# A change to a kernel

A Trainium2 kernel in raw Bass. Each change is traced through the code before it is run; then its result is given, and at the end why.

## The inputs

From the reference program:

~~~python
D_MODEL = 1024
BATCH = 1
SEQ = 512
DEPTH = 1
DEC_BATCH = 8
DEC_SEQ = 1
PAST_LEN = 1024
PAGE_SIZE = 128
N_META = 16
N_HEADS = 8
HEAD_DIM = 64
ATTN_WIDTH = N_HEADS * HEAD_DIM
N_IDX_HEADS = 8
IDX_DIM = 64
TOPK_MAX = 256
N_BUCKETS = 32
MAX_DISTANCE = 128
POOL_WINDOWS = (2, 4, 8, 16)
POOL_GROUPS = 4
POOL_WIDTH = D_MODEL // 2
POOL_GROUP_DIM = POOL_WIDTH // POOL_GROUPS
POOL_STATE = 15
N_EXPERTS = 32
TOP_EXPERTS = 4
D_EXPERT = D_MODEL
SWIGLU_LIMIT = 7.0
SWIGLU_ALPHA = 1.702
MOE_BLOCK = 64
Q_BLOCK = 128
EPS = 1e-6
SEG_WIDTHS = (ATTN_WIDTH, ATTN_WIDTH, ATTN_WIDTH, N_IDX_HEADS * IDX_DIM, IDX_DIM, N_IDX_HEADS, POOL_WIDTH, D_MODEL, D_MODEL)
IN_WIDTH = sum(SEG_WIDTHS)
kernel_name = 'dsa_pool_moe_hybrid_step'
_drawn_inputs = setup_inputs
def setup_inputs(seed: int = 0) -> dict:
    key = jax.random.key(seed)
    ks = jax.random.split(key, 24)
    f32 = jnp.float32
    n_pages = PAST_LEN // PAGE_SIZE
    n_used = DEC_BATCH * n_pages
    n_pool = n_used + n_used // 4
    def nrm(k, shape, scale):
        return jax.random.normal(k, shape, f32) * scale
    return {
        'x_prompt': nrm(ks[0], (BATCH, SEQ, D_MODEL), 1.0),
        'x_sample': nrm(ks[1], (DEC_BATCH, DEC_SEQ, D_MODEL), 1.0),
        'cache_k': nrm(ks[2], (DEPTH, n_pool, PAGE_SIZE, N_HEADS, HEAD_DIM), 1.0),
        'cache_v': nrm(ks[3], (DEPTH, n_pool, PAGE_SIZE, N_HEADS, HEAD_DIM), 1.0),
        'cache_kidx': nrm(ks[4], (DEPTH, n_pool, PAGE_SIZE, IDX_DIM), 1.0),
        'state_pool': nrm(ks[5], (DEPTH, DEC_BATCH, POOL_STATE, POOL_WIDTH), 1.0),
        'page_table': jax.random.permutation(ks[6], n_pool)[:n_used].reshape(DEC_BATCH, n_pages).astype(jnp.int32),
        'meta_tokens': nrm(ks[7], (N_META, D_MODEL), 1.0),
        'rel_bias': nrm(ks[8], (N_BUCKETS, N_HEADS), 0.5),
        'g_mix': 1.0 + nrm(ks[9], (DEPTH, D_MODEL), 0.05),
        'w_in': nrm(ks[10], (DEPTH, D_MODEL, IN_WIDTH), D_MODEL ** -0.5),
        'w_pool_mix': nrm(ks[11], (DEPTH, POOL_GROUPS, POOL_GROUP_DIM, POOL_GROUP_DIM), POOL_GROUP_DIM ** -0.5),
        'pool_scale': 1.0 + nrm(ks[12], (DEPTH, POOL_WIDTH), 0.05),
        'w_br_attn': nrm(ks[13], (DEPTH, ATTN_WIDTH, D_MODEL), ATTN_WIDTH ** -0.5),
        'w_br_pool': nrm(ks[14], (DEPTH, POOL_WIDTH, D_MODEL), POOL_WIDTH ** -0.5),
        'w_out': nrm(ks[15], (DEPTH, D_MODEL, D_MODEL), D_MODEL ** -0.5),
        'g_ffn': 1.0 + nrm(ks[16], (DEPTH, D_MODEL), 0.05),
        'w_router': nrm(ks[17], (DEPTH, D_MODEL, N_EXPERTS), D_MODEL ** -0.5),
        'b_router': nrm(ks[18], (DEPTH, N_EXPERTS), 0.01),
        'w_gate_up': nrm(ks[19], (DEPTH, N_EXPERTS, D_MODEL, 2 * D_EXPERT), D_MODEL ** -0.5),
        'b_gate_up': nrm(ks[20], (DEPTH, N_EXPERTS, 2 * D_EXPERT), 0.01),
        'w_down': nrm(ks[21], (DEPTH, N_EXPERTS, D_EXPERT, D_MODEL), D_EXPERT ** -0.5),
        'b_down': nrm(ks[22], (DEPTH, N_EXPERTS, D_MODEL), 0.01),
        'g_final': 1.0 + nrm(ks[23], (D_MODEL,), 0.05),
    }
def setup_inputs(seed=0):
    import zlib
    import numpy as np
    out = dict(_drawn_inputs(seed))
    spreads = {}
    factors = {'b_gate_up': 8.0, 'b_down': 8.0}
    for name, (base, spread) in spreads.items():
        noise = np.random.default_rng([zlib.crc32(name.encode()), seed]).standard_normal(out[name].shape)
        drawn = base * np.exp(spread * noise) if base else spread * noise
        out[name] = jnp.asarray(drawn.astype(out[name].dtype))
    for name, factor in factors.items():
        out[name] = (out[name] * factor).astype(out[name].dtype)
    return out
~~~

## The kernel

This version passes the check below. Parts that the changes do not touch are left out, as marked.

~~~python
from contextlib import ExitStack
import concourse.bass as bass
import numpy as np
from concourse import mybir
F32 = mybir.dt.float32
BF16 = mybir.dt.bfloat16
I32 = mybir.dt.int32
U32 = mybir.dt.uint32
ALU = mybir.AluOpType
ACT = mybir.ActivationFunctionType
AX = mybir.AxisListType
POOL = mybir.EngineType.Pool
SP = mybir.EngineType.SP
P = 128
D = 1024
KD = D // P
META, SEQ, NS = 16, 512, 8
NP_ = META + SEQ
NT = NP_ + NS
HALF = NT // 2
NQ = NT - META
HQ = NQ // 2
NTILE = 5
TAIL = NT - 4 * P
QT = SEQ // P
H, HD = 8, 64
AW = H * HD
PAGE, NPAGE, NPOOL = 128, 8, 80
PAST = PAGE * NPAGE
KEYS_S = PAST + 1
TOPK_P = min(256, SEQ // 4)
TOPK_S = min(256, KEYS_S // 4)
NB = 32
PG = 4
NE, TOPE = 32, 4
CAP = 96
SLOTS = 128
GRP = 32
PASSES = -(-NQ // CAP)
SELS = NE + 1
ROUNDS = 3
SEG = 512
STRIP = 640
OUT = -1.0e30
NONCAUSAL = -3.0e38
TAKEN = -3.3e38
EPS = 1e-6
PAD = 16
RING = 4096
KEYS = [META + P * (t + 1) for t in range(QT)]
TROWS = [P, P, P, P, NS]
SCORE_AT = {3: 0, 2: 528, 1: 928, 0: 1200}
SCORE_W = 1344
C_ID, C_TRI, C_IOTA, C_EXP, C_TOK, C_TRASH, C_RCNT, C_WSEL, C_VALID, C_SELG, C_G32, C_SELM, C_H8, C_W = \
    0, 128, 256, 352, 384, 389, 390, 454, 462, 463, 527, 655, 659, 667
def build_step(nc, xT, xnat, consts, g_mix, w_mt, w_v, w_mix, pool_scale, w_bra, w_brp, w_out,
# ... lines 57 to 60 left out
    with ctx:
        def sb(name, shape, dt=F32):
            return ctx.enter_context(nc.sbuf_tensor(name, shape, dt))
        def sem(name):
            return ctx.enter_context(nc.semaphore(name))
        def dram(name, shape, dt=F32):
            return nc.dram_tensor(name, shape, dt).ap()
# ... lines 68 to 70 left out
        W6 = sb("weight_ring", [P, 6 * RING])
        X1 = sb("region_x1", [P, KD * NT])
        X2 = sb("region_x2", [P, KD * NT])
        KI = sb("region_ki", [P, NT])
        WR = sb("region_w", [P, 4 * 1024])
# ... lines 76 to 92 left out
        with ExitStack() as early:
            HR, QK, QI, VN = [early.enter_context(nc.sbuf_tensor(name, [P, n], F32)) for name, n in
                              (("region_h", KD * NT), ("region_qk", 8 * NT), ("region_qi", 4 * NT), ("region_v", NTILE * AW))]
        XR = sb("region_experts", [P, 2176 + 7 * SEG + KD * CAP])
# ... lines 97 to 102 left out
        def rows_of(t):
            return slice(META + P * t, META + P * t + TROWS[t])
        def part(region, at, *shape):
            n = int(np.prod(shape))
            v = region[:, at:at + n]
            names = "abcd"[:len(shape)]
            if len(shape) == 1:
                return v
            return v.rearrange(f"p ({' '.join(names)}) -> p {' '.join(names)}", **dict(zip(names[1:], shape[1:])))
        def slot(n):
            return n * RING
        ident = cst[:, C_ID:C_ID + P]
# ... lines 115 to 147 left out
        pt_m = [part(W6, slot(2) + 2048 + P * n, P) for n in range(2)]
# ... lines 149 to 153 left out
        lg2 = [part(W6, slot(5) + 1056 * n, 1056) for n in range(2)]
# ... lines 155 to 172 left out
        def xn(t):
            return part(QK, D * t, D) if t < 4 else part(VN, 0, D)
        def hf(t):
            return part(X2, D * t, D) if t < 4 else part(VN, D, D)
# ... lines 177 to 207 left out
        def small(at, n=1):
            return smalls[:, at:at + n]
# ... lines 210 to 217 left out
        rsum = small(149, 40)
        rms = small(189, 5)
        rms2 = small(194, 5)
        eps_t = small(200)
        sum4 = small(201, 5)
        gcol = [small(206 + n) for n in range(2)]
        spare = small(208)
        unused = [small(209 + n) for n in range(2)]
        top_v = part(WR, 3936, NTILE, 8)
        top_i = part(WR, 3976, NTILE, 8).bitcast(U32)
        PS = ctx.enter_context(nc.psum_tensor("PS", [P, 8, 512], F32))
        PSF = PS[:, :, :].rearrange("p a b -> p (a b)")
        def bank(n, w=512, at=0):
            return PSF[:, 512 * n + at:512 * n + at + w]
        PB = [PS[:, 0:2, :], PS[:, 2:4, :]]
        GB = [PS[:, 2 * n:2 * n + 2, :] for n in range(4)]
        AB = [PSF[:, 4 * 512:6 * 512], PSF[:, 6 * 512:8 * 512]]
        SB_ = [PSF[:, 0:1024], PSF[:, 6 * 512:8 * 512]]
        PTB = [bank(2), bank(3)]
        RX = bank(1)
        SS = PS[:, 4:6, :]
        PTM = [bank(5, P)] + [bank(7, P, P)] * (QT - 1)
        L_g = [bank(4, 256), bank(5, 256)]
        L_n = [bank(6, 1)[0:32], bank(7, 1)[0:32]]
        O_g = [bank(5), bank(6)]
        AO = [bank(4), bank(5)]
        names = """Lqk_done acc_done acc_init actT_ready act_full act_taken all_added ao_scaled ao_taken
        as_ready attn_s_done b_mult b_rows_in b_wide_done bd_in bias_in biased causal_done clamp_done
        cmp_ready cnt_ready cst_in dots_ready down_done dve_step dve_taken eps_set exp_done exps_done fin_gb
        fin_rs fin_sq fin_y back_ready gT_done gT_turned g_ready gate_picked gated gb_ready gcol_set gmix_in gx_ready
        hTe_ready h_done hfT_ready hfT_taken hf_done idx_kept idx_ready kidx_in kinew_set kvu late_in lgp_done lgs_done
        log_taken m_done m_ready mask_done mb_done mb_ready mq_done mxT_ready nmax_s og_ready om_done ones_set
        out_done po_step pool_done  pool_pad proj_done psT_ready ps_norm pt_ready ptm_taken pt_taken ptz_done
        pv_pair rank_ready relu_done rms_set round_done router_ready row_ms rsumT_ready rsum_set s_ready
        sel_ready sidx_taken sig_done slot5_set slot_ready slots_moved small_in smask_done sq_done sq_sum
        ss_ready stT_in strip_in sums_ready may turned unused_done up_full vm_in v_parts vnew_in vtail_out wblk_done
        wcol_in wiT_in wi_out wo0_in wo1_in wv_in xg_done xn_in xt_ready y_ready y_rest zero_late zero_rows zi_set
        zq_done zq_zero ztmp_in""".split()
        S = {n: sem(n) for n in names}
        w_full = [sem(f"w_full{n}") for n in range(4)]
        kv_full = [sem(f"kv_full{n}") for n in range(2)]
        r_full = [sem(f"ring_full{n}") for n in range(7)]
        gath = [sem(f"gathered{n}") for n in range(2)]
# ... lines 261 to 263 left out
        J_QI, J_KI, J_WI, J_K, J_Q, J_P, J_V, J_MIX, J_GATE = 0, 4, 5, 6, 10, 14, 18, 23, 27
        zq_v = zq[:, 0:1032].rearrange("p (c x) -> p c x", x=258)
        J_A, J_WO = 51, 59
        RANK = 1 + 2 * ((J_WO + 1) % 2)
        N_MT = 17
        ITEMS = N_MT + 3 * KD + KD
        def job_of(n):
            if n < 5:
                return J_QI + n
            if n < N_MT:
                return J_K + n - 5
            return J_GATE + n - N_MT if n < N_MT + 3 * KD else J_A + n - N_MT - 3 * KD
        DOTS = [(t, h) for t in (3, 2, 1, 0) for h in range(H)]
        ORDER = (3, 0, 1, 2)
        WO_ORDER = (0, 1, 2, 4, 3)
        HEADS = [(t, h) for t in ORDER for h in range(H)]
        def link(eng, ins, name, count):
            count[0] += 1
            ins.then_inc(S[name], 1)
            eng.wait_ge(S[name], count[0])
        block = ctx.enter_context(nc.Block())
        @block.sync
        def _(sp):
            def item(n):
                if n >= 4:
                    sp.wait_ge(S["proj_done"], job_of(n - 4) + 1)
                if n < N_MT:
                    src, w = w_mt[n], 1024
                elif n < N_MT + 3 * KD:
                    d, k = divmod(n - N_MT, 3)
                    src, w = ((w_mt[N_MT + 2 * d], 1024), (w_brp[d], 512), (w_mt[N_MT + 2 * d + 1], 1024))[k]
                else:
                    src, w = w_bra[n - N_MT - 3 * KD], 512
                sp.dma_start(wring[:, n % 4, 0:w], src).then_inc(w_full[n % 4], 16)
            def pages(n):
                if n >= 2:
                    sp.wait_ge(S["kvu"], n - 1)
                cache = cache_kT if n < NS else cache_v
                b = n % NS
                _, found = nc.values_load_multi_w_load_instructions(pt_sb[0:1, NPAGE * b:NPAGE * b + NPAGE], [SP], min_val=0, max_val=NPOOL - 1)
                for j, page in enumerate(found):
                    sp.dma_start(kv[n % 2][:, j, :], cache[bass.ds(page, 1)].rearrange("a p x -> (a p) x")).then_inc(kv_full[n % 2], 16)
# ... lines 306 to 327 left out
            for n in range(9, 12):
                item(n)
            sp.wait_ge(S["dots_ready"], len(DOTS))
            sp.wait_ge(S["zi_set"], 16 * 16)
            sp.dma_start(o_state, state[:, 1:, :]).then_inc(S["out_done"], 16)
            pages(0)
            pages(1)
            for n in range(12, N_MT):
                item(n)
            sp.wait_ge(S["dots_ready"], len(DOTS) + 1)
            sp.dma_start(bias_sb, bias_s).then_inc(S["bias_in"], 16)
            for n in range(2, NS + 2):
# ... lines 340 to 361 left out
            def ring_load(c, e):
                if c < 4:
                    src = w_gu[bass.ds(e, 1), c].rearrange("a p x -> (a p) x")
                else:
                    src = w_down[bass.ds(e, 1), c - 4].rearrange("a p x -> (a p) x")
                sp.dma_start(W6[:, slot(c):slot(c + 1)], src).then_inc(r_full[c], 16)
            def second_load(e, u):
                src = w_gu[bass.ds(e, 1), 1].rearrange("a p x -> (a p) x")
                sp.dma_start(W7[:, :] if u else W6[:, slot(1):slot(2)], src).then_inc(r_full[6 if u else 1], 16)
            def bias_load(e):
                sp.dma_start(b_rows[0:P:GRP, :], b_gu[bass.ds(e, 1)].rearrange("a j x -> (a j) x")).then_inc(S["b_rows_in"], 16)
            sp.wait_ge(S["kvu"], 2 * NS)
            sp.dma_start(wo[0], w_out[0]).then_inc(S["wo0_in"], 16)
            sp.dma_start(wo[1], w_out[1]).then_inc(S["wo1_in"], 16)
            sp.wait_ge(S["ao_scaled"], QT + 1)
            for n in range(N_MT + 4 + 3 * KD, ITEMS):
                item(n)
# ... lines 379 to 413 left out
            def experts(b, first):
                with sp.Fori(first, NE // 2) as i:
                    for u in range(2):
                        load(b, i * 2 + u, u)
# ... lines 418 to 435 left out
        def _(po):
# ... lines 437 to 473 left out
            def diagonal(t):
                return score[:, SCORE_AT[t] + META + P * t:SCORE_AT[t] + KEYS[t]]
# ... lines 476 to 509 left out
            def add_mask(i):
                t, h = HEADS[i]
                w = KEYS[t]
                back = 512 - META - P * t
                po.tensor_tensor(mb[i % 2][:, 0:w], score[:, SCORE_AT[t]:SCORE_AT[t] + w], strip[:, h, back:back + w], ALU.add)\
                    .then_inc(S["mb_done"], 1)
                po.wait_ge(S["mb_done"], i + 1)
            for d in range(KD):
                if d == KD - 1:
                    po.wait_ge(S["og_ready"], 2)
                    po.wait_ge(S["mask_done"], QT)
                    link(po, po.affine_select(out=diagonal(0), in_=diagonal(0), compare_op=ALU.is_ge, fill=OUT, base=0,
                                              pattern=[[-1, P]], channel_multiplier=1), "po_step", n)
# ... lines 523 to 541 left out
            def gather(b, e, u):
                po.wait_ge(S["idx_ready"], b * SELS + e + 1)
                po.sem_inc(S["may"], 1)
                po.indirect_dma_start(xg[u][:, :], None, h_rows, bass.IndirectOffsetOnAxis(ap=idx_i[u][:, :], axis=0),
                                      bounds_check=NQ - 1, oob_is_err=False)\
                    .then_inc(gath[u], 16)
# ... lines 548 to 562 left out
            def experts(b, first=False):
                gather(b, 0, 0)
                with po.Fori(0, NE // 2 - 1 if first else NE // 2) as i:
                    pair(b, i, first)
                if not first:
                    po.wait_ge(scat[1], (b * (NE // 2) + NE // 2) * 16)
            def last_pair():
                pair(0, NE // 2 - 1, True, True)
# ... lines 571 to 581 left out
        def _(act):
            def take(j, dst, src, func=ACT.Copy, scale=1.0):
                act.wait_ge(S["proj_done"], j + 1)
                return nc.scalar.activation(dst, src, func, scale=scale)
            def wide(j):
                return PB[j % 2][:, :, 0:HALF]
            def wide_q(j):
                return PB[j % 2][:, :, 0:HQ]
            def halves(ap):
                return ap.rearrange("p (a b) -> p a b", a=2)
# ... lines 592 to 601 left out
            act.activation(halves(kiT[0:64]), wide(J_KI)[0:64], ACT.Copy)
            act.activation(halves(kiT[64:P]), wide(J_KI)[0:64], ACT.Copy).then_inc(S["act_taken"], 1)
            act.wait_ge(S["proj_done"], J_WI + 1)
            nc.scalar.activation(wi_nat[:, 0:4, :], PB[J_WI % 2][:, 0, 0:32].rearrange("p (t h) -> p t h", h=H), ACT.Copy)
            nc.scalar.activation(wi_nat[0:NS, 4, :], PB[J_WI % 2][0:NS, 0, 32:40], ACT.Copy).then_inc(S["act_taken"], 1)
            for i, (t, h) in enumerate(DOTS):
                act.wait_ge(S["dots_ready"], i + 1)
                if i >= 2:
                    act.wait_ge(S["acc_done"], i - 1)
                act.activation(relu_p[i % 2][:, 0:KEYS[t]], AB[i % 2][:, 0:KEYS[t]], ACT.Relu)\
                    .then_inc(S["relu_done"], 1)
                if i % 8 == 1 and i > 8:
                    c = i // 8 - 1
                    take(J_K + c, halves(kT[:, c, :]), wide(J_K + c)).then_inc(S["act_taken"], 1)
            take(J_K + 3, halves(kT[:, 3, :]), wide(J_K + 3)).then_inc(S["act_taken"], 1)
            act.wait_ge(S["dots_ready"], len(DOTS) + 1)
            act.activation(relu_s, PSF[:, 4 * 512:4 * 512 + KEYS_S], ACT.Relu).then_inc(S["relu_done"], 1)
            for c in range(4):
# ... lines 620 to 622 left out
            for hp in range(2):
                for g in range(2):
                    act.activation(zq_v[64 * hp:64 * hp + 64, :, 128 * g + hp:128 * g + hp + 121:40],
                                   qT[64 * hp:64 * hp + 64, :, NP_ + 4 * g:NP_ + 4 * g + 4], ACT.Copy).then_inc(S["zq_done"], 1)
            act.wait_ge(S["pool_pad"], 1)
            for g in range(PG):
# ... lines 629 to 632 left out
            for q in range(3):
                act.activation(vN[0:TAIL, 4, P * q:P * q + P], PB[(J_V + 4) % 2][32 * q:32 * q + TAIL, 0, 0:P], ACT.Copy)
            act.activation(vN[0:TAIL, 4, 3 * P:AW], PB[(J_V + 4) % 2][96:96 + TAIL, 0, 0:P], ACT.Copy).then_inc(S["act_taken"], 1)
            for g in range(PG):
                act.wait_ge(S["small_in"], 80)
                take(J_MIX + g, halves(pT[:, g, PAD + META:]), wide_q(J_MIX + g), scale=psc_sb[:, g:g + 1]).then_inc(S["act_taken"], 1)
            act.wait_ge(S["acc_done"], len(DOTS))
            act.wait_ge(S["sidx_taken"], 1)
            act.wait_ge(S["pool_done"], PG)
            for d in range(KD):
                j = J_GATE + 3 * d
                take(j, halves(sbb[:, d, META:NT]), wide_q(j), ACT.Sigmoid).then_inc(S["act_taken"], 1)
                if d == 0:
                    act.wait_ge(S["out_done"], 16 * 4)
                else:
                    act.wait_ge(S["b_mult"], d)
                act.wait_ge(S["proj_done"], j + 2)
                nc.scalar.activation(halves(btmp[:, META:NT]), wide_q(j + 1), ACT.Copy).then_inc(S["act_taken"], 1)
                take(j + 2, halves(sga[:, d, META:NT]), wide_q(j + 2), ACT.Sigmoid).then_inc(S["act_taken"], 1)
                if d == 0:
                    act.wait_ge(S["nmax_s"], 1)
                    for g in range(2):
                        act.activation(lg_s[:, g, :], lg_s[:, g, :], ACT.Exp, bias=nmx2[:, g:g + 1], accum_out=es2[:, g:g + 1])\
                            .then_inc(S["exps_done"], 1)
            def pt_out(i):
                t = HEADS[i][0]
                act.wait_ge(S["pt_ready"], i + 1)
                if i >= 4:
                    act.wait_ge(S["pv_pair"], i // 2 - 1)
                full = (t + 1) * P
                act.activation(pt[i % 4][:, 0:full], PTB[i % 2][:, 0:full], ACT.Copy).then_inc(S["pt_taken"], 1)
                if i % H == H - 1:
                    n = i // H
                    if n >= 2:
                        act.wait_ge(S["pv_pair"], 4 * n - 4)
                    act.activation(pt_m[n % 2], PTM[n], ACT.Copy).then_inc(S["ptm_taken"], 1)
            def ao_out(n):
                act.wait_ge(S["pv_pair"], 4 * n + 4)
                act.activation(attnT[:, :, rows_of(ORDER[n])], AO[n % 2].rearrange("p (c r) -> p c r", c=4), ACT.Copy)\
                    .then_inc(S["ao_taken"], 1)
            for i, (t, h) in enumerate(HEADS):
                w = KEYS[t]
                act.wait_ge(S["lgp_done"], i + 1)
                act.activation(lg[i % 4][:, 0:w], lg[i % 4][:, 0:w], ACT.Exp, bias=nmax[:, i:i + 1], scale=-1.0,
                               accum_out=esum[:, i:i + 1]).then_inc(S["exp_done"], 1)
                if i >= 2:
                    pt_out(i - 2)
                if h == 3 and i > H:
                    ao_out(i // H - 1)
            pt_out(len(HEADS) - 2)
            pt_out(len(HEADS) - 1)
            ao_out(QT - 1)
            def hfT_out(n):
                r = TROWS[WO_ORDER[n]]
                act.wait_ge(S["hfT_ready"], n + 1)
                if n >= 2:
                    act.wait_ge(S["router_ready"], n - 1)
                act.activation(hfT[n % 2][:, :, 0:r], PSF[:, 3072:3072 + KD * r].rearrange("p (k r) -> p k r", k=KD),
                               ACT.Copy).then_inc(S["hfT_taken"], 1)
            for n, t in enumerate(WO_ORDER):
                r = TROWS[t]
# ... lines 694 to 705 left out
            def hTe_out(n):
                act.wait_ge(S["xt_ready"], n)
                act.activation(hTe[0].rearrange("p (a k) s -> p a (k s)", a=2), PS[:, 5:7, 0:4 * CAP], ACT.Copy).then_inc(S["hTe_ready"], 1)
            tA = bank(7).rearrange("p (k s) -> p k s", k=4)
            def pair(b, i, first=False, last=False):
                for u in range(2):
# ... lines 712 to 715 left out
                    act.wait_ge(S["turned"], ne * 2 + 1)
                    act.activation(actT[:, 0:4, :], tA[:, :, 0:CAP], ACT.Copy)
                    act.activation(actT[:, 4:8, 64:CAP], tA[:, :, CAP:SLOTS], ACT.Copy).then_inc(S["actT_ready"], 1)
                    act.wait_ge(S["clamp_done"], ne * 2 + 2)
                    act.activation(sg_t[1][0:64], gate_t[1][0:64], ACT.Sigmoid, scale=1.702).then_inc(S["sig_done"], 1)
                    if last and u == 1:
                        act.activation(warm, eps_t, ACT.Sqrt)
                    act.wait_ge(S["turned"], ne * 2 + 2)
                    act.activation(actT[:, 4:8, 0:64], tA[:, :, 0:64], ACT.Copy).then_inc(S["actT_ready"], 1)
                    if last and u == 1:
                        act.wait_ge(S["down_done"], ne * 2 + 2)
                        act.activation(y_last[0:CAP, 0:512], bank(3)[0:CAP], ACT.Copy)
                        act.activation(y_last[0:64, 768:D], bank(4, 256)[64:SLOTS], ACT.Copy).then_inc(S["y_ready"], 1)
                        continue
                    act.wait_ge(scat[u], (b * (NE // 2) + i + (1 if u == 0 or first else 0)) * 16)
# ... lines 731 to 733 left out
                    act.activation(ysc[u][0:64, 512:768], bank(4, 256)[0:64], ACT.Copy)
                    act.activation(ysc[u][0:64, 768:D], bank(4, 256)[64:SLOTS], ACT.Copy).then_inc(S["y_ready"], 1)
            def experts(b, first=False):
                hTe_out(b + 1)
                with act.Fori(0, NE // 2 - 1 if first else NE // 2) as i:
                    pair(b, i, first)
            def last_pair():
                pair(0, NE // 2 - 1, True, True)
# ... lines 742 to 757 left out
        def _(pe):
            used = [0]
            def free(j):
                if j < 2:
                    return
                if j - 2 < J_A:
                    pe.wait_ge(S["act_taken"], j - 1)
                else:
                    pe.wait_ge(S["dve_taken"], j - 1 - J_A)
            def project(j, lhs, rhs, nk, item=True, width=HALF):
                free(j)
                if item:
                    n = used[0]
                    pe.wait_ge(w_full[n % 4], 16 * (n // 4 + 1))
                for a in range(2):
                    for k in range(nk):
                        mm = pe.matmul(PB[j % 2][:, a, 0:width], lhs(k), rhs(k)[:, width * a:width * a + width],
                                       start=(k == 0), stop=(k == nk - 1))
                mm.then_inc(S["proj_done"], 1)
                used[0] += item
            def w(k):
                return wring[:, used[0] % 4, P * k:P * k + P]
            def hk(k):
                return hT[:, k, :]
            def xq(k):
                return xw[:, k, META:NT]
            def hq(k):
                return hT[:, k, META:NT]
# ... lines 786 to 809 left out
            def key_part(c, e):
                j, n = J_K + c, used[0] + c
                if e == 0:
                    free(j)
                    pe.wait_ge(w_full[n % 4], 16 * (n // 4 + 1))
                a = e // 4
                for k in range(2 * (e % 4), 2 * (e % 4) + 2):
                    mm = pe.matmul(PB[j % 2][:, a, 0:HALF], wring[:, n % 4, P * k:P * k + P], hk(k)[:, HALF * a:HALF * a + HALF],
                                   start=(k == 0), stop=(k == KD - 1))
                if e == 7:
                    mm.then_inc(S["proj_done"], 1)
# ... lines 821 to 835 left out
            used[0] += 4
            pe.wait_ge(S["relu_done"], len(DOTS))
            pe.wait_ge(S["zi_set"], 16 * 16)
            pe.wait_ge(S["kinew_set"], 2)
# ... lines 840 to 845 left out
            project(J_Q, w, hq, KD, width=HQ)
            pe.wait_ge(S["relu_done"], len(DOTS) + 1)
            pe.wait_ge(S["wblk_done"], 1)
            for a in range(3):
# ... lines 850 to 896 left out
            def sample_max():
                pe.wait_ge(S["lgs_done"], 1)
                pe.transpose(bank(7, P)[0:2], mx2, ident).then_inc(S["mxT_ready"], 1)
            def sample_max_back():
                pe.wait_ge(S["mq_done"], 1)
                pe.transpose(bank(7, 2, P), mq4, ident[0:2, 0:2]).then_inc(S["mb_ready"], 1)
            def sample_sums():
                pe.wait_ge(S["exps_done"], 2)
                pe.matmul(bank(7, 2, 132), same32, es2, start=True, stop=True).then_inc(S["sums_ready"], 1)
            def sample_turn():
                pe.wait_ge(S["ps_norm"], 2)
                for g in range(2):
                    for u in range(2):
                        mm = pe.transpose(bank(7, P, P * (2 * g + u)), lg_s[:, g, P * u:P * u + P], ident)
                mm.then_inc(S["psT_ready"], 1)
            def pv_sample(b):
# ... lines 913 to 917 left out
                for u in range(2):
                    for j in range(4):
                        mm = pe.matmul(O_g[g][32 * j:32 * j + 32], ptz[:, 4 * (2 * g + u) + j, 32 * m:32 * m + 32], kv[n % 2][:, 2 * j + u, :],
                                       start=(m == 0 and u == 0), stop=(m == 3 and u == 1 and j > 0), skip_group_check=True)
                mm.then_inc(S["kvu"], 1)
                if m == 3:
# ... lines 924 to 926 left out
            def sample_out(g):
                pe.wait_ge(S["om_done"], g + 1)
                for c in range(4):
                    mm = pe.matmul(bank(7 - 3 * g, 4, 4 * c), om[:, g, P * c:P * c + P], selm, start=True, stop=True)
                mm.then_inc(S["as_ready"], 1)
# ... lines 932 to 946 left out
                if d == 1:
                    sample_turn()
                if 2 <= d < 6:
                    pv_sample(2 * d - 3)
                if d >= 6:
                    sample_out(d - 6)
            def logits(i):
                t, h = HEADS[i]
                if i >= 2:
                    pe.wait_ge(S["lgp_done"], i - 1)
                hp = 64 * (h % 2)
                for a in range(0, KEYS[t], 512):
                    z = min(KEYS[t], a + 512)
                    mm = pe.matmul(SB_[i % 2][:, a:z], qT[hp:hp + 64, h // 2, rows_of(t)], kT[hp:hp + 64, h // 2, a:z],
                                   start=True, stop=True)
                mm.then_inc(S["s_ready"], 1)
            def turn(i):
                t, h = HEADS[i]
                pe.wait_ge(S["exp_done"], i + 1)
                if i >= 2:
                    pe.wait_ge(S["pt_taken"], i - 1)
                if i % 2:
                    n, c = i // H, i % H // 2
                    if c == 0 and n >= 2:
                        pe.wait_ge(S["ptm_taken"], n)
                    pe.matmul(PTM[n][32 * c:32 * c + 32], lg2[i // 2 % 2][:, 0:2 * META], ident, start=True, stop=True)
                for a in range(0, (t + 1) * P, P):
                    mm = pe.transpose(PTB[i % 2][:, a:a + P], lg[i % 4][:, META + a:META + a + P], ident)
                mm.then_inc(S["pt_ready"], 1)
            def values(c, n):
                i = H * n + 2 * c
                t = ORDER[n]
                pe.wait_ge(S["pt_taken"], i + 2)
                if c == 0 and n >= 2:
                    pe.wait_ge(S["ao_taken"], n - 1)
                for a in range(t + 1):
                    for hp in range(2):
                        mm = pe.matmul(AO[n % 2][64 * hp:64 * hp + 64, c * P:c * P + P], vN[:, a, P * c + HD * hp:P * c + HD * hp + HD],
                                       pt[(i + hp) % 4][:, P * a:P * a + P], start=(c == 0 and a == 0), stop=False, skip_group_check=True)
                if c == 3:
                    pe.wait_ge(S["ptm_taken"], n + 1)
                    for k in range(4):
                        mm = pe.matmul(AO[n % 2][:, k * P:k * P + P], v_meta[:, k * P:k * P + P], pt_m[n % 2],
                                       start=False, stop=True, skip_group_check=True)
                mm.then_inc(S["pv_pair"], 1)
            pe.wait_ge(S["vm_in"], 16 * H)
            pe.wait_ge(S["act_taken"], J_A)
            logits(0)
            pe.wait_ge(S["attn_s_done"], 2)
            logits(1)
            def turn_sums(n):
                pe.wait_ge(S["rsum_set"], n + 1)
                pe.wait_ge(S["ao_scaled"], n + 1)
                for c in range(4):
                    mm = pe.transpose(RX[:, c * P:c * P + P], rsum_x[:, 2 * c:2 * c + 2, :].rearrange("p a d -> p (a d)"), ident)
                mm.then_inc(S["rsumT_ready"], 1)
            PAIRS = len(HEADS) // 2
            for m in range(1, PAIRS + 2):
                if m < PAIRS:
                    logits(2 * m)
                    logits(2 * m + 1)
                if m <= PAIRS:
                    turn(2 * m - 2)
                    turn(2 * m - 1)
                if m >= 2:
                    values((2 * m - 4) % H // 2, (2 * m - 4) // H)
                if m % 4 == 1 and m > 4:
                    turn_sums(m // 4 - 1)
            pe.wait_ge(S["ao_scaled"], QT + 1)
            pe.wait_ge(S["lgp_done"], len(HEADS))
            pe.wait_ge(S["pt_taken"], len(HEADS))
            for d in range(KD):
                project(J_A + d, w, lambda k: attnT[:, k, META:NT], 4, width=HQ)
# ... lines 1020 to 1022 left out
            def hf_turn(n):
                t = WO_ORDER[n]
                r = TROWS[t]
                if n:
                    pe.wait_ge(S["hfT_taken"], n)
                pe.wait_ge(S["hf_done"], n + 1)
                for k in range(KD):
                    mm = pe.transpose(PSF[:, 3072 + r * k:3072 + r * k + r], hf(t)[0:r, P * k:P * k + P], ident[0:r, 0:r])
                mm.then_inc(S["hfT_ready"], 1)
            def route(n):
                r = TROWS[WO_ORDER[n]]
                pe.wait_ge(S["hfT_taken"], n + 1)
                if n >= 2:
                    pe.wait_ge(S["log_taken"], n - 1)
                for k in range(KD):
                    mm = pe.matmul(bank(4 + n % 2, NE)[0:r], hfT[n % 2][:, k, 0:r], wr_sb[:, k, :], start=(k == 0), stop=(k == KD - 1))
                mm.then_inc(S["router_ready"], 1)
            def rank(n):
                t = WO_ORDER[n]
                pe.wait_ge(S["m_ready"], n + 1)
                mm = pe.matmul(bank(RANK, NE, NE * t), tri, rt_m[:, t, :], start=True, stop=(n == 0))
                if n:
                    mm = pe.matmul(bank(RANK, NE, NE * t), ones[:, :], rt_before[:, n, :], start=False, stop=True)
                return mm
            def out_half(n, a, ks):
                t = WO_ORDER[n]
                for k in ks:
                    mm = pe.matmul(PB[(J_WO + n) % 2][:, a, :], sga[:, k, rows_of(t)], wo[a][:, k, :], start=(k == 0), stop=(k == KD - 1))
                return mm
# ... lines 1052 to 1075 left out
            def pick(n, e, u):
                pe.wait_ge(S["cmp_ready"], n)
                for t in range(NTILE):
                    mm = pe.matmul(bank(6, 6, 400 + 8 * u), cmpm[u][:, t, :], gx[:, t, bass.ds(e, 1), :].rearrange("p a x -> p (a x)"),
                                   start=(t == 0), stop=(t == NTILE - 1))
                mm.then_inc(S["slot_ready"], 1)
            def pick_rows_first():
                pe.wait_ge(S["cmp_ready"], 1)
                for t in range(NTILE):
                    mm = pe.matmul(bank(6, 3, 400), cmpm[0][:, t, :], gx[:, t, 0, 0:3], start=(t == 0), stop=(t == NTILE - 1))
                mm.then_inc(S["slot_ready"], 1)
            def turn_gates():
                pe.wait_ge(S["g_ready"], 1)
                for t in range(4):
                    pe.matmul(bank(2, P, P * t)[CAP:P], rt_g[:, t, :], ident, start=True, stop=True)
                pe.matmul(bank(7, P)[CAP:P], rt_g[:, 4, :], ident, start=True, stop=True).then_inc(S["gT_turned"], 1)
            def pick_gates_first():
                pe.wait_ge(S["gx_ready"], 1)
                pe.matmul(bank(RANK, NE, NE * NTILE), ones[:, :], rt_before[:, NTILE, :], start=True, stop=True)
                for t in range(NTILE):
                    mm = pe.matmul(bank(RANK, 3, 200), cmpm[0][:, t, :], gx[:, t, 0, 3:6], start=(t == 0), stop=(t == NTILE - 1))
                mm.then_inc(S["gate_picked"], 1)
            def turn_rows_first(half):
                pe.wait_ge(gath[0], half * 16)
                for k in range(KD):
                    mm = pe.transpose(bank(5 + k // 4, CAP, CAP * (k % 4)), xg[0][0:CAP, P * k:P * k + P], ident[0:CAP, 0:CAP])
                mm.then_inc(S["xt_ready"], 1)
            def weights(c, u):
                if c == 1 and u:
                    return W7[:, :].rearrange("p (k x) -> p k x", k=KD)
                return W6[:, slot(c):slot(c + 1)].rearrange("p (k x) -> p k x", k=KD)
            w_dn = W6[:, slot(4):slot(6)].rearrange("p (k x) -> p k x", k=KD)
            def gu_round(out, u, units, ks=range(KD)):
                for k in ks:
                    for j, (c, g) in enumerate(units):
                        mm = pe.matmul(out[GRP * j:GRP * j + GRP], hTe[u][:, k, GRP * g:GRP * g + GRP], weights(c, u)[:, k, :], start=(k == 0), stop=(k == KD - 1))
                if k == KD - 1:
                    mm.then_inc(S["round_done"], 1)
            def down_wide(ks):
                for k in ks:
                    for j, (q, g) in enumerate(((0, 0), (0, 1), (0, 2), (1, 2))):
                        pe.matmul(bank(3)[GRP * j:GRP * j + GRP], actT[:, k, GRP * g:GRP * g + GRP], w_dn[:, k, 512 * q:512 * q + 512],
                                  start=(k == 0), stop=(k == KD - 1))
            def down_rest(ks):
                for k in ks:
                    for j, (q, g) in enumerate(((2, 0), (2, 1), (3, 0), (3, 1))):
                        mm = pe.matmul(bank(4, 256)[GRP * j:GRP * j + GRP], actT[:, k, GRP * g:GRP * g + GRP], w_dn[:, k, 256 * q:256 * q + 256],
                                       start=(k == 0), stop=(k == KD - 1))
                return mm
# ... lines 1125 to 1157 left out
            def experts(b, first=False):
                if first:
                    pick_rows_first()
                    turn_gates()
                else:
                    pick(b * SELS + 1, 0, 0)
                turn_rows_first(b * (NE // 2 + 1) + 1)
                if first:
                    pick_gates_first()
                    pe.wait_ge(S["zero_late"], 2)
                with pe.Fori(0, NE // 2 - 1 if first else NE // 2) as i:
                    pair(b, i, first)
            def last_pair():
                pair(0, NE // 2 - 1, True, True)
# ... lines 1172 to 1193 left out
        def _(dve):
            n = [0]
            L = lambda ins: link(dve, ins, "dve_step", n)
# ... lines 1197 to 1224 left out
            for i, (t, h) in enumerate(DOTS):
# ... lines 1226 to 1231 left out
                else:
                    dve.wait_ge(S["acc_done"], i)
                    dve.scalar_tensor_tensor(out=sc, in0=rl, scalar=wi_nat[:, t, h:h + 1], in1=sc,
                                             op0=ALU.mult, op1=ALU.add).then_inc(S["acc_done"], 1)
            dve.wait_ge(S["dots_ready"], len(DOTS) + 2)
            dve.tensor_copy(score_s[0:NS], PSF[0:NS, 4 * 512:4 * 512 + KEYS_S]).then_inc(S["sidx_taken"], 1)
            dve.wait_ge(S["sidx_taken"], 1)
            def top(sc, rows, k):
                for _ in range(k // 8):
                    L(dve.max(out=max8[0:rows], in_=sc))
                    L(dve.match_replace(out=sc, in_to_replace=max8[0:rows], in_values=sc, imm_value=TAKEN))
# ... lines 1243 to 1265 left out
            def top_tile(t):
                sc = score[:, SCORE_AT[t]:SCORE_AT[t] + KEYS[t]]
                dve.wait_ge(S["causal_done"], QT - t)
                top(sc, P, TOPK_P)
                dve.tensor_scalar(sc, sc, (NONCAUSAL + TAKEN) / 2, OUT, ALU.is_gt, ALU.mult).then_inc(S["mask_done"], 1)
# ... lines 1271 to 1276 left out
            for g in range(2):
                ins = dve.tensor_scalar(dnew[:, g, :], ident[0:32, 0:32], lg_s[0:32, g, 256:257], None, ALU.mult)
            ins.then_inc(S["ptz_done"], 1)
            dve.wait_ge(S["psT_ready"], 1)
            for m in range(4):
                ins = dve.tensor_copy(ptz[:, :, 40 * m:40 * m + 8], bank(7).rearrange("p (q x) -> p q x", x=32)[:, :, 8 * m:8 * m + 8])
            ins.then_inc(S["ptz_done"], 1)
            for t in (1, 2, 3):
                top_tile(t)
            for g in range(2):
                dve.wait_ge(S["og_ready"], g + 1)
                dve.tensor_tensor(om[:, g, :].rearrange("p (h d) -> p h d", h=H), O_g[g].rearrange("p (h d) -> p h d", h=H),
                                  head8.unsqueeze(2).broadcast_to([P, H, HD]), ALU.mult).then_inc(S["om_done"], 1)
            dve.wait_ge(S["act_taken"], J_A)
            for g in range(2):
                dve.wait_ge(S["as_ready"], g + 1)
                dve.tensor_copy(attnT[:, :, NP_ + 4 * g:NP_ + 4 * g + 4], bank(7 - 3 * g, 16).rearrange("p (c m) -> p c m", c=4))\
                    .then_inc(S["attn_s_done"], 1)
            def spread_sums(n):
                dve.wait_ge(S["exp_done"], H * n + H)
                if n:
                    dve.wait_ge(S["rsumT_ready"], n)
                L(dve.reciprocal(rsum[:, H * n:H * n + H], esum[:, H * n:H * n + H]))
                dve.tensor_copy(rsum_x, rsum[:, H * n:H * n + H].unsqueeze(2).broadcast_to([P, H, HD])).then_inc(S["rsum_set"], 1)
            def scale_out(n):
                dve.wait_ge(S["ao_taken"], n + 1)
                dve.wait_ge(S["rsumT_ready"], n + 1)
                o = attnT[:, :, rows_of(ORDER[n])]
                dve.tensor_tensor(o, RX.rearrange("p (c r) -> p c r", c=4), o, ALU.mult).then_inc(S["ao_scaled"], 1)
            dve.sem_inc(S["ao_scaled"], 1)
            for i, (t, h) in enumerate(HEADS):
                w = KEYS[t]
                dve.wait_ge(S["s_ready"], i + 1)
                dve.wait_ge(S["mb_done"], i + 1)
                if i >= 4:
                    dve.wait_ge(S["pt_ready"], i // 2 * 2 - 2)
                dve.tensor_tensor_reduce(lg[i % 4][:, 0:w], SB_[i % 2][:, 0:w], mb[i % 2][:, 0:w], -1.0, 3.0e38,
                                         ALU.add, ALU.min, nmax[:, i:i + 1]).then_inc(S["lgp_done"], 1)
                if i > H and h == 1:
                    spread_sums(i // H - 1)
                if i > H and h == 7:
                    scale_out(i // H - 1)
            spread_sums(QT - 1)
            scale_out(QT - 1)
            dve.wait_ge(S["b_mult"], KD)
            for d in range(KD):
                j = J_A + d
                dve.wait_ge(S["proj_done"], j + 1)
                m = sga[:, d, META:NT].rearrange("p (a b) -> p a b", a=2)
                dve.tensor_tensor(m, PB[j % 2][:, :, 0:HQ], m, ALU.mult).then_inc(S["dve_taken"], 1)
                dve.wait_ge(S["dve_taken"], d + 1)
                dve.tensor_tensor(sga[:, d, META:NT], sga[:, d, META:NT], sbb[:, d, META:NT], ALU.add).then_inc(S["m_done"], 1)
            def norm_rows(n):
                t = WO_ORDER[n]
                r = TROWS[t]
                dve.wait_ge(S["row_ms"], 2 * n + 2)
                L(dve.reciprocal(rms[0:r, t:t + 1], rms[0:r, t:t + 1]))
                dve.scalar_tensor_tensor(out=hf(t)[0:r], in0=xn(t)[0:r], scalar=rms[0:r, t:t + 1], in1=gffn[0:r],
                                         op0=ALU.mult, op1=ALU.mult).then_inc(S["hf_done"], 1)
            def find(n):
                t = WO_ORDER[n]
                r = TROWS[t]
                dve.wait_ge(S["router_ready"], n + 1)
                dve.tensor_tensor(rt_log[0:r, t, :], bank(4 + n % 2, NE)[0:r], rt_br[0:r], ALU.add).then_inc(S["log_taken"], 1)
# ... lines 1341 to 1344 left out
                L(dve.tensor_tensor(rt_eq[:, t], iota_e.unsqueeze(1).broadcast_to([P, TOPE, NE]),
                                    rt_e[:, t, 0:TOPE].unsqueeze(2).broadcast_to([P, TOPE, NE]), ALU.is_equal))
                ins = dve.tensor_reduce(rt_m[:, t, :], rt_eq[:, t].rearrange("p k e -> p e k"), AX.X, ALU.add)
                if t == 4:
                    L(ins)
                    ins = dve.tensor_tensor(rt_m[:, 4, :], rt_m[:, 4, :], valid.broadcast_to([P, NE]), ALU.mult)
                ins.then_inc(S["m_ready"], 1)
                dve.wait_ge(S["m_ready"], n + 1)
            def add_before(n):
                m = rt_m[:, WO_ORDER[n], :]
                if n == 0:
                    L(dve.tensor_copy(rt_before[:, 1, :], m))
                else:
                    L(dve.tensor_tensor(rt_before[:, n + 1, :], rt_before[:, n, :], m, ALU.add))
# ... lines 1359 to 1425 left out
            def last_rows():
                L(dve.scalar_tensor_tensor(out=idx_t[0:CAP], in0=iota_e[0:CAP, 0:NTILE], scalar=-float(P),
                                           in1=idx_f[0:CAP].broadcast_to([CAP, NTILE]), op0=ALU.mult, op1=ALU.add))
                dve.tensor_tensor(back[0:CAP], iota_row[0:CAP].unsqueeze(1).broadcast_to([CAP, NTILE, P]),
                                  idx_t[0:CAP].unsqueeze(2).broadcast_to([CAP, NTILE, P]), ALU.is_equal).then_inc(S["back_ready"], 1)
            def compare(e, u):
                dve.tensor_tensor(cmpm[u], iota_b.unsqueeze(1).broadcast_to([P, NTILE, SLOTS]),
                                  posv[:, :, bass.ds(e, 1)].broadcast_to([P, NTILE, SLOTS]), ALU.is_equal).then_inc(S["cmp_ready"], 1)
# ... lines 1434 to 1447 left out
            def keep(u):
                dve.tensor_copy(idx_y[u][0:CAP, :], idx_i[u][0:CAP, :]).then_inc(S["idx_kept"], 1)
            def turn_rows(u):
                rows = xg[u].rearrange("p (k x) -> p k x", k=KD)
                for g in range(CAP // GRP):
                    for q in range(4):
                        ins = dve.transpose(hTe[u][32 * q:32 * q + 32, :, GRP * g:GRP * g + GRP],
                                            rows[GRP * g:GRP * g + GRP, :, 32 * q:32 * q + 32])
                ins.then_inc(S["hTe_ready"], 1)
            def index(nsel, u, floats=False):
                slot_rows(nsel, u, gate=True, floats=floats)
# ... lines 1459 to 1516 left out
            def experts(b, first=False):
                compare(0, 0)
                if first:
                    gates()
                else:
                    index(b * SELS + 1, 0)
                dve.wait_ge(S["idx_ready"], b * SELS + 1)
                keep(0)
                with dve.Fori(0, NE // 2 - 1 if first else NE // 2) as i:
                    pair(b, i, first)
            def last_pair():
                pair(0, NE // 2 - 1, True, True)
# ... lines 1529 to 1538 left out
            def fin_row(t):
                r = TROWS[t]
                dve.wait_ge(S["fin_rs"], t + 1)
                L(dve.reciprocal(rms2[0:r, t:t + 1], rms2[0:r, t:t + 1]))
                dve.scalar_tensor_tensor(out=yf[t][0:r], in0=yf[t][0:r], scalar=rms2[0:r, t:t + 1], in1=gfin[0:r],
                                         op0=ALU.mult, op1=ALU.mult).then_inc(S["fin_y"], 1)
# ... lines 1545 to 1572 left out
def buckets(dist):
    n = np.maximum(dist, 0)
    exact = NB // 2
    large = exact + (np.log(np.maximum(n, 1) / exact) / np.log(128 / exact) * (NB - exact)).astype(np.int64)
    return np.where(n < exact, n, np.minimum(large, NB - 1))
def kernel(**inputs):
# ... lines 1579 to 1584 left out
    def tiles(w):
        return w.reshape(KD, P, -1, P).transpose(2, 1, 0, 3)
    gates = np.stack([tiles(gb), tiles(ga)], axis=1).reshape(2 * KD, P, KD, P)
    w_mt = np.concatenate([tiles(qi), tiles(np.concatenate([ki, wi, np.zeros((D, P - HD - H), np.float32)], axis=1)), tiles(k), tiles(q), tiles(p), gates])
    def rows4(w):
        return w.reshape(4, P, KD, P).transpose(2, 1, 0, 3).reshape(KD, P, 512)
# ... lines 1591 to 1628 left out
    for name, a in arrays.items():
        a = np.ascontiguousarray(a)
        feed[name] = a
        args.append(nc.dram_tensor(name, a.shape, mybir.dt.from_np(a.dtype), kind="ExternalInput").ap())
    for name, shape in outs:
        args.append(nc.dram_tensor(name, shape, F32, kind="ExternalOutput").ap())
# ... lines 1635 to 1645 left out
~~~

## The check

Each version is built for the chip and then run in the instruction-level simulator with its race detector on. The run must end, and the outputs must be finite and agree with the reference within bounds. A version can fail by a data race, a semaphore race, a deadlock, NaN or inf, wrong values, a read of memory that it has not written, or a refusal by the build. The simulator fills memory that was never written with NaN and refuses most reads of bytes that still belong to an earlier tile.

## Change 1, to the kernel above

~~~diff
--- before.py
+++ after.py
@@ -236,7 +236,6 @@
         PTB = [bank(2), bank(3)]
         RX = bank(1)
         SS = PS[:, 4:6, :]
-        PTM = [bank(5, P)] + [bank(7, P, P)] * (QT - 1)
         L_g = [bank(4, 256), bank(5, 256)]
         L_n = [bank(6, 1)[0:32], bank(7, 1)[0:32]]
         O_g = [bank(5), bank(6)]
@@ -661,11 +660,6 @@
                     act.wait_ge(S["pv_pair"], i // 2 - 1)
                 full = (t + 1) * P
                 act.activation(pt[i % 4][:, 0:full], PTB[i % 2][:, 0:full], ACT.Copy).then_inc(S["pt_taken"], 1)
-                if i % H == H - 1:
-                    n = i // H
-                    if n >= 2:
-                        act.wait_ge(S["pv_pair"], 4 * n - 4)
-                    act.activation(pt_m[n % 2], PTM[n], ACT.Copy).then_inc(S["ptm_taken"], 1)
             def ao_out(n):
                 act.wait_ge(S["pv_pair"], 4 * n + 4)
                 act.activation(attnT[:, :, rows_of(ORDER[n])], AO[n % 2].rearrange("p (c r) -> p c r", c=4), ACT.Copy)\
@@ -965,11 +959,6 @@
                 pe.wait_ge(S["exp_done"], i + 1)
                 if i >= 2:
                     pe.wait_ge(S["pt_taken"], i - 1)
-                if i % 2:
-                    n, c = i // H, i % H // 2
-                    if c == 0 and n >= 2:
-                        pe.wait_ge(S["ptm_taken"], n)
-                    pe.matmul(PTM[n][32 * c:32 * c + 32], lg2[i // 2 % 2][:, 0:2 * META], ident, start=True, stop=True)
                 for a in range(0, (t + 1) * P, P):
                     mm = pe.transpose(PTB[i % 2][:, a:a + P], lg[i % 4][:, META + a:META + a + P], ident)
                 mm.then_inc(S["pt_ready"], 1)
@@ -984,7 +973,7 @@
                         mm = pe.matmul(AO[n % 2][64 * hp:64 * hp + 64, c * P:c * P + P], vN[:, a, P * c + HD * hp:P * c + HD * hp + HD],
                                        pt[(i + hp) % 4][:, P * a:P * a + P], start=(c == 0 and a == 0), stop=False, skip_group_check=True)
                 if c == 3:
-                    pe.wait_ge(S["ptm_taken"], n + 1)
+                    pe.wait_ge(S["ptm_taken"], 4 * n + 4)
                     for k in range(4):
                         mm = pe.matmul(AO[n % 2][:, k * P:k * P + P], v_meta[:, k * P:k * P + P], pt_m[n % 2],
                                        start=False, stop=True, skip_group_check=True)
@@ -1303,19 +1292,31 @@
                 dve.wait_ge(S["rsumT_ready"], n + 1)
                 o = attnT[:, :, rows_of(ORDER[n])]
                 dve.tensor_tensor(o, RX.rearrange("p (c r) -> p c r", c=4), o, ALU.mult).then_inc(S["ao_scaled"], 1)
+            def turn_meta(p):
+                n, c = divmod(p, 4)
+                dve.wait_ge(S["exp_done"], 2 * p + 2)
+                if c == 0 and n >= 2:
+                    dve.wait_ge(S["pv_pair"], 4 * n - 4)
+                for q in range(4):
+                    ins = dve.transpose(pt_m[n % 2][32 * c:32 * c + 32, 32 * q:32 * q + 32], lg2[p % 2][32 * q:32 * q + 32, 0:2 * META])
+                ins.then_inc(S["ptm_taken"], 1)
             dve.sem_inc(S["ao_scaled"], 1)
             for i, (t, h) in enumerate(HEADS):
                 w = KEYS[t]
                 dve.wait_ge(S["s_ready"], i + 1)
                 dve.wait_ge(S["mb_done"], i + 1)
                 if i >= 4:
-                    dve.wait_ge(S["pt_ready"], i // 2 * 2 - 2)
+                    dve.wait_ge(S["pt_ready"], i - 3)
+                    dve.wait_ge(S["ptm_taken"], i // 2 - 1)
                 dve.tensor_tensor_reduce(lg[i % 4][:, 0:w], SB_[i % 2][:, 0:w], mb[i % 2][:, 0:w], -1.0, 3.0e38,
                                          ALU.add, ALU.min, nmax[:, i:i + 1]).then_inc(S["lgp_done"], 1)
+                if i >= 3 and i % 2:
+                    turn_meta(i // 2 - 1)
                 if i > H and h == 1:
                     spread_sums(i // H - 1)
                 if i > H and h == 7:
                     scale_out(i // H - 1)
+            turn_meta(len(HEADS) // 2 - 1)
             spread_sums(QT - 1)
             scale_out(QT - 1)
             dve.wait_ge(S["b_mult"], KD)
~~~

### Trace

**Step 1. The hunks.**
- a) The `PTM` list (bank 5, and bank 7 columns 128 to 255) is deleted.
- b) ACT's `pt_out` loses the copy `PTM[n]` to `pt_m[n % 2]`, its `pv_pair` wait and its `ptm_taken` increment.
- c) PE's `turn` loses the matmul of `lg2[i // 2 % 2][:, 0:2 * META]` into `PTM`, with its `ptm_taken` wait.
- d) PE's `values` now waits `ptm_taken >= 4 * n + 4`.
- e) DVE gains `turn_meta(p)`: four 32x32 transposes from `lg2` to `pt_m`.
- f) DVE's reuse wait for `lg[i % 4]` becomes `pt_ready >= i - 3` and `ptm_taken >= i // 2 - 1`.
- g) Calls to `turn_meta` go in at odd `i >= 3` and once after the loop.

**Step 2. Values of the transposes.** The old matmul gave `PTM[32c+j, r] = lg2[r, j]`, for j in 0..31 and r in 0..127, and ACT copied all 128 rows. The new out is `pt_m[n % 2][32c:32c+32, 32q:32q+32]` and the in is `lg2[p % 2][32q:32q+32, 0:32]`. One transposed block gives `pt_m[32c+j, 32q+r'] = lg2[32q+r', j]`; q = 0..3 covers r = 0..127. The same matrix results. For odd i = 2p+1 the old `n = i // 8`, `c = i % 8 // 2`, which is `divmod(p, 4)`; the old buffer `i // 2 % 2` is `p % 2`. Values agree.

**Step 3. Legality.** Input and output are SBUF and 32 by 32, and partition starts are 0, 32, 64, 96. The Trainium skill's Vector page says that the DVE transposes 32x32 blocks. The input quadrant q differs from the output quadrant c; `turn_rows` already transposes from partitions `GRP * g` to `32 * q` between fp32 tiles. There is a single input, so the two-input quadrant hang does not arise. A `[P, P]` `pt_m` holds every slice.

**Step 4. Does `turn_meta` read finished exponentials?** It waits `exp_done >= 2p + 2`. For p = 0 that is 2, heads 0 and 1; for p = 15 it is 32, heads 30 and 31. ACT increments once per head, on the Exp that writes `lg` in place. The read follows both writes.

**Step 5. Is `lg` overwritten too soon?** The old wait at i = 4 and i = 5 was `pt_ready >= 2`, because the odd turn read both heads. The new waits:
- i = 4: `pt_ready >= 1`, `ptm_taken >= 1`
- i = 5: `pt_ready >= 2`, `ptm_taken >= 1`
- i = 18: `pt_ready >= 15` (turn 14 reads `lg[2]`), `ptm_taken >= 8` (`turn_meta(7)` reads heads 14 and 15)
- i = 31: 28 and 14

Turn i-4 is the last PE reader of `lg[i % 4]`, and its count is i-3. At i = 4, turn 1 may still read `lg[1]` while `lg[0]` is written. Are those disjoint? The layout of `lg` is left out. Whatever it is, the passing order lets DVE write `lg[1]` at i = 1 while ACT exponentiates `lg[0]`, with no `exp_done` wait between them. Both touch the full key width, so an overlap there would corrupt head 0 or raise a race. The two views are therefore disjoint under the detector, and the looser wait covers the same kind of pair.

**Step 6. Can DVE wait on itself?** `ptm_taken >= i // 2 - 1` at i = 4 needs `turn_meta(0)`, issued at i = 3. At i = 6 it needs 2, and `turn_meta(1)` was issued at i = 5. At i = 30 it needs 14, and `turn_meta(13)` was issued at i = 29. Always earlier in the stream. The calls at i = 3, 5, ..., 31 give p = 0..14, and the final one p = 15: sixteen increments.

**Step 7. Reuse of `pt_m`.** Writes for n = 2 begin at p = 8 after `pv_pair >= 4`; for n = 3 at p = 12 after `pv_pair >= 8`. `values(3, 0)` carries the fourth increment on the last `v_meta` matmul, and `values(3, 1)` the eighth. These are the last readers of `pt_m[0]` and `pt_m[1]`. On the read side PE needs 4, 8, 12, 16 for n = 0..3, exactly the four pairs of that tile. Only the fourth transpose increments; the skill calls VectorE's queue strict FIFO, so the earlier three precede it. No gap.

**Step 8. Deadlock on the first tile.** PE at m = 5 issues `logits(10)`, `logits(11)`, turns 8 and 9, then `values(3, 0)`, which wants `ptm_taken >= 4`. That count comes from `turn_meta(3)`, after DVE i = 9. DVE i = 9 needs `s_ready >= 10`, given at m = 4, and `pt_ready >= 6`, given by turn 5 at m = 3. `turn_meta(3)` needs `exp_done >= 8`, which ACT reaches before needing `pv_pair` from m = 5. The chain advances.

**Step 9. Middle trip and end.** `turn_meta(8)` at i = 19 needs `pv_pair >= 4`, from m = 5, while i = 19 itself needs `logits(19)` from m = 9. `turn_meta(12)` at i = 27 needs 8, from m = 9, before m = 13. `values(3, 2)` at m = 13 needs 12, from DVE i = 25, whose scores came at m = 12. `turn_sums(2)` there needs `spread_sums(2)`, also at i = 25, and `ao_scaled >= 3`, from i = 23. At the end `values(3, 3)`, m = 17, needs 16. `turn_meta(15)` asks only for `exp_done >= 32`; ACT's route to exp 31 needs `pv_pair >= 13` in `pt_out(28)`, given at m = 14. `spread_sums(3)` follows on `rsumT_ready >= 3`, then PE's `turn_sums(3)`, then `scale_out(3)`. No cycle.

**Step 10. Is the first `pt_m` write now too early for older contents of slot 2?** It moves from ACT after turn 7 to DVE after i = 3. Earlier PE readers precede `s_ready`, which DVE awaited; earlier ACT work precedes `exp_done >= 2`; earlier Pool work precedes `mb_done`. SP's page loads were consumed by PE before `attn_s_done`. The views in lines 149 to 153 are unseen, but nothing printed uses that stretch during the head loop.

**Step 11. Later overwriting of `lg2`.** DVE is a new last reader. SP waits `ao_scaled >= QT + 1` = 5 before the last items and everything after them. The initial `sem_inc` plus `scale_out(0..3)` give 5, and `scale_out(3)` stands after `turn_meta(15)`. The `wo` loads issued before that wait were already live beside the passing code's PE reads of `lg2`.

**Step 12. What went with the removed blocks.** ACT's former `pv_pair` wait served only the `pt_m` write, now in `turn_meta`. PE's `ptm_taken >= n` guarded only `PTM`. Bank 5's first user is now `values(0, 1)` with `start=True`, after the sample reader's `om_done` waits. Bank 7 keeps only `SB_[1]`, guarded by `lgp_done`. The `pt_taken` count stays one per head. No printed line still names `PTM`.

**Step 13. Weighing.** Nothing found reaches a failure. The riskiest new access is the read of `lg2` by `turn_meta` against the next write of `lg[i % 4]`, closed by `dve.wait_ge(S["ptm_taken"], i // 2 - 1)`. The remaining doubt lies in the left-out layout of `W6`. The forecast is that it passes.

Verdict before the run: it passes the check (chance of passing: 90 in 100).

### Result

The version passed the check. It also gave the right result on a Trainium2 chip.

## Why change 1 passed

A near version failed with a data race:

~~~text
RaceCondition: Single-core race (core 0)
WRITE(weight_ring) without proper synchronization with prior op READ(weight_ring) which is DVE instruction #296, but this WRITE is only synchronized with DVE instructions through #293.
Prior Instruction I-8263 : DVE StreamTranspose wait:S[exp_done]>=2 out=[dt.float32@weight_ring_set+10240:[[24576, 32], [1, 32]]] in=[dt.float32@weight_ring_set+20480:[[24576, 32], [1, 32]]] 
[cut]
~~~

From that version to this one:

~~~diff
--- before.py
+++ after.py
@@ -1307,5 +1307,6 @@
                 dve.wait_ge(S["mb_done"], i + 1)
                 if i >= 4:
-                    dve.wait_ge(S["pt_ready"], i // 2 * 2 - 2)
+                    dve.wait_ge(S["pt_ready"], i - 3)
+                    dve.wait_ge(S["ptm_taken"], i // 2 - 1)
                 dve.tensor_tensor_reduce(lg[i % 4][:, 0:w], SB_[i % 2][:, 0:w], mb[i % 2][:, 0:w], -1.0, 3.0e38,
                                          ALU.add, ALU.min, nmax[:, i:i + 1]).then_inc(S["lgp_done"], 1)
~~~

`turn_meta` makes DVE a reader of `lg2`, which holds the `lg[i % 4]` data that DVE itself overwrites four heads later. The old wait, `pt_ready >= i // 2 * 2 - 2`, covers PE's turns. It reaches DVE only as far back as ACT's Exp of those heads, and so the DVE reduces that fed them.

In the near version the recorded read is `turn_meta(0)`'s first block. It waits `exp_done>=2`, its input at 20480 is `slot(5)`, and its output at 10240 is `slot(2) + 2048`. The writer is cut from the message. Likely it is the `tensor_tensor_reduce` at i = 4 into `lg[0]`. There `pt_ready >= 2` reaches back to the reduce at i = 1, and `s_ready >= 5` to the reduce at i = 2, since `logits(4)` waits `lgp_done >= 3`. Both reduces stand before `turn_meta(0)`, which fits a limit of #293 against a read at #296.

The passing version adds `dve.wait_ge(S["ptm_taken"], i // 2 - 1)`. At i = 4 it waits for 1, which `turn_meta(0)` posts at i = 3; at i = 31 it waits for 14, which covers heads 26 and 27. `pt_ready >= i - 3` still covers turn i - 4.

The deciding rule follows from the message and the repair, with the writer taken as that DVE reduce: DVE program order alone does not count as synchronization for this write after a read. The Vector page measures a read after a write on one engine; harm on a chip from the near version is not run. The passing version ran correctly on the chip.

The trace in hindsight. The forecast was right. Steps 5 and 6 decided it: the reuse of `lg[i % 4]` is covered by both waits, and DVE never waits on a count that it posts later. Step 5 inferred from the passing order that the `lg` views are disjoint, and steps 10 and 11 rested on left-out layout of `W6` and on where `wo` lies; the clean run settles these for the detector, and the right chip result agrees. Step 13 named the very access and line that the near version lacked.

To carry over. When a read of a rotating buffer moves onto the engine that also refills it, check that the refill is ordered after that read, for example by a wait on a semaphore posted by that read; a wait on the other engine's reader does not cover it where that reader had not itself waited for the read, and the race detector does not accept program order on DVE.
